# A change to a kernel

A Trainium2 kernel in Tile. Each change is traced through the code before it is run; then its result is given, and at the end why.

## The inputs

From the reference program:

~~~python
D_MODEL = 1024
BATCH = 1
SEQ = 256
DEPTH = 4
N_MIXERS = 3
EPS = 1e-6
D_FF = 2816
CONV_WIDTH = 3
MLA_HEADS = 16
Q_LORA = 256
KV_LORA = 128
QK_NOPE = 64
QK_ROPE = 32
QK_HEAD = QK_NOPE + QK_ROPE
V_HEAD = 64
ROPE_THETA = 10000.0
Q_BLOCK = 128
SG_WIDTH = D_MODEL
SG_GROUPS = 8
SG_CHUNK = 128
N_A = (DEPTH + 2) // 3
N_B = (DEPTH + 1) // 3
N_C = DEPTH // 3
kernel_name = "hybrid_interleaved_macaron_trunk"
_drawn_inputs = setup_inputs
def setup_inputs(seed: int = 0) -> dict:
    key = jax.random.key(seed)
    ks = jax.random.split(key, 24)
    def nrm(k, shape, fan_in):
        return jax.random.normal(k, shape, jnp.float32) * fan_in ** -0.5
    def gain(k, shape):
        return 1.0 + 0.05 * jax.random.normal(k, shape, jnp.float32)
    x = jax.random.normal(ks[0], (BATCH, SEQ, D_MODEL), jnp.float32)
    start = jax.random.randint(ks[1], (BATCH,), 0, 4096, dtype=jnp.int32)
    positions = (start[:, None] + jnp.arange(SEQ, dtype=jnp.int32)[None, :]).astype(jnp.int32)
    return {
        "x": x,
        "positions": positions,
        "norm_g": gain(ks[2], (DEPTH, 3, D_MODEL)),
        "ffn_gate": nrm(ks[3], (DEPTH, 2, D_MODEL, D_FF), D_MODEL),
        "ffn_up": nrm(ks[4], (DEPTH, 2, D_MODEL, D_FF), D_MODEL),
        "ffn_down": nrm(ks[5], (DEPTH, 2, D_FF, D_MODEL), D_FF),
        "conv_w_in": nrm(ks[6], (N_A, D_MODEL, 3 * D_MODEL), D_MODEL),
        "conv_k": nrm(ks[7], (N_A, CONV_WIDTH, D_MODEL), CONV_WIDTH),
        "conv_w_out": nrm(ks[8], (N_A, D_MODEL, D_MODEL), D_MODEL),
        "mla_w_a": nrm(ks[9], (N_B, D_MODEL, Q_LORA + KV_LORA + QK_ROPE), D_MODEL),
        "mla_q_norm": gain(ks[10], (N_B, Q_LORA)),
        "mla_w_uq": nrm(ks[11], (N_B, Q_LORA, MLA_HEADS * QK_HEAD), Q_LORA),
        "mla_kv_norm": gain(ks[12], (N_B, KV_LORA)),
        "mla_w_ukv": nrm(ks[13], (N_B, KV_LORA, MLA_HEADS * (QK_NOPE + V_HEAD)), KV_LORA),
        "mla_q_gain": gain(ks[14], (N_B, QK_HEAD)),
        "mla_k_gain": gain(ks[15], (N_B, QK_HEAD)),
        "mla_w_o": nrm(ks[16], (N_B, MLA_HEADS * V_HEAD, D_MODEL), MLA_HEADS * V_HEAD),
        "sg_w_in": nrm(ks[17], (N_C, D_MODEL, 2 * SG_WIDTH), D_MODEL),
        "sg_v_norm": gain(ks[18], (N_C, SG_WIDTH)),
        "sg_w_s": nrm(ks[19], (N_C, SG_GROUPS, SG_CHUNK, SG_CHUNK), SG_CHUNK),
        "sg_b": 1.0 + 0.1 * jax.random.normal(ks[20], (N_C, SG_GROUPS, SG_CHUNK), jnp.float32),
        "sg_w_out": nrm(ks[21], (N_C, SG_WIDTH, D_MODEL), SG_WIDTH),
    }
def setup_inputs(seed=0):
    import zlib
    import numpy as np
    out = dict(_drawn_inputs(seed))
    spreads = {}
    factors = {'mla_q_norm': 6.496,
     'mla_kv_norm': 4.813,
     'mla_q_gain': 6.925,
     'mla_k_gain': 6.985,
     'sg_v_norm': 12.716,
     'sg_b': 4.614}
    for name, (base, spread) in spreads.items():
        noise = np.random.default_rng([zlib.crc32(name.encode()), seed]).standard_normal(out[name].shape)
        drawn = base * np.exp(spread * noise) if base else spread * noise
        out[name] = __import__('jax').numpy.asarray(drawn.astype(out[name].dtype))
    for name, factor in factors.items():
        out[name] = (out[name] * factor).astype(out[name].dtype)
    return out
~~~

## The kernel

This version passes the check below. Parts that the changes do not touch are left out, as marked.

~~~python
import math
from collections import deque
from contextlib import ExitStack
from fractions import Fraction
import numpy as np
import concourse.bass as bass
import concourse.tile as tile
from concourse import bass_utils, mybir
from concourse._compat import with_exitstack
from concourse.masks import make_identity
F32 = mybir.dt.float32
F32R = mybir.dt.float32r
BF16 = mybir.dt.bfloat16
I32 = mybir.dt.int32
AF = mybir.ActivationFunctionType
ALU = mybir.AluOpType
AX = mybir.AxisListType
PSUM = bass.MemoryType.PSUM
DRAM = bass.MemoryType.DRAM
ET = mybir.EngineType
P = 128
D = 1024
SEQ = 256
NT = SEQ // P
NK = D // P
DFF = 2816
EPS = 1e-6
DEPTH = 4
HEADS = 16
QL, KVL = 256, 128
NOPE, ROPE, VH = 64, 32, 64
QH = NOPE + ROPE
GROUPS = 8
MASKED = -(2.0 ** 100)
UNIT = 1024
N_UNITS = 9
N_RAW = 6
N_SLOTS = 29
N_BIG = 4
N_DRAM = 5
AHEAD = 4
CHAIN_AHEAD = 3
LAG = 4
CLOSE_AT, CLOSE_LAG = 10, 1
H_READ, H_TAKE, SEVENS_READ = 7, 2, 5
SEVENS, RATE, SETUP_RATE = (3, 4), 1.5, 0.8
SEVENS_TAIL = 10
DOWN_TAIL, OUT_TAIL = 12, 4
X_TURN, X_WRITE, X_READ, X_TAKE = 2, 1, 3, 12
IDLE_FIRST, IDLE_DMA, IDLE_PE, IDLE_MLA = 1, 2, 2, 4
K_POOL, K_SUM, K_SCALE, K_TURN, Q_ROPE, Q_TURN, Q_SUM, Q_WAIT = 2, 2, 3, 2, 1, 3, 3, 3
Q_POOL, R_POOL = 2, 0
S_TURN, PV, O_TURN, O_WAIT = (5, 4), 2, 2, (3, 3)
T0_PACE = 2
C_TURN, C_WAIT = 2, 0
U_WAIT = (4, 0)
WARM = (4, 6)
MANUAL = {ET.PE, ET.Activation, ET.DVE, ET.Pool, ET.SP}
FF_CHUNKS = [(c, min(512, DFF - c)) for c in range(0, DFF, 512)]
class Blank:
    def __getattr__(self, _):
        return self
    def __call__(self, *_, **__):
        return self
    def __getitem__(self, _):
        return self
class Weights:
    def __init__(self, nc, raw_pool, pool, matrices, order):
        self.nc, self.raw_pool, self.pool, self.matrices = nc, raw_pool, pool, matrices
        self.rehearsed = order is None
        self.order = order or []
        self.index = {key: n for n, key in enumerate(self.order)}
        self.made = []
        self.half_made = []
        self.loaded = []
        self.held = 0
        self.wanted = 0
    def load(self, upto):
        while len(self.loaded) < min(upto, len(self.order)):
            m, k, n, c0, width, _ = self.order[len(self.loaded)]
            view = self.matrices[m[0]][m[1:]].rearrange("(kt p) n -> p kt n", p=P)[:, k : k + n, c0 : c0 + width]
            raw = self.raw_pool.tile([P, n, width], F32, tag="raw", name=f"raw{len(self.loaded)}")
            self.nc.sync.dma_start(out=raw, in_=view)
            self.loaded.append(raw)
    def make(self):
        u = len(self.made)
        if u == len(self.order):
            return
        _, _, n, _, width, _ = self.order[u]
        self.load(u + 1)
        hi = self.pool.tile([P, n, width], F32R, tag="whi", name=f"whi{u}")
        lo = self.pool.tile([P, n, width], F32R, tag="wlo", name=f"wlo{u}")
        for part in self.parts(u, n):
            self.nc.scalar.activation(hi[:, part], self.loaded[u][:, part], AF.Copy)
        self.made.append((hi, lo, n))
        self.half_made.append((hi, lo, self.loaded[u], u + 1 + N_RAW, self.parts(u, n)))
    def parts(self, u, n):
        return [slice(k, k + 1) for k in range(n)] if u < 2 else [slice(0, n)]
    def complete(self):
        for hi, lo, src, upto, parts in self.half_made:
            for part in parts:
                self.nc.vector.tensor_tensor(out=lo[:, part], in0=src[:, part], in1=hi[:, part].bitcast(F32), op=ALU.subtract)
            self.wanted = max(self.wanted, upto)
        self.half_made.clear()
        self.hold(0)
    def hold(self, by):
        self.held += by
        if not self.held:
            self.load(self.wanted)
    def get(self, key, ahead):
        if self.rehearsed:
            if key not in self.index:
                self.index[key] = len(self.order)
                self.order.append(key)
            return Blank(), Blank(), key[2]
        u = self.index[key]
        for _ in range(2):
            if len(self.made) < min(len(self.order), u + ahead):
                self.make()
        return self.made[u]
@with_exitstack
def trunk(ctx: ExitStack, tc: tile.TileContext, x, positions, norm_g, ffn_gate, ffn_up, ffn_down,
          conv_w_in, conv_k, conv_w_out, mla_w_a, mla_q_norm, mla_w_uq, mla_kv_norm, mla_w_ukv,
          mla_q_gain, mla_k_gain, mla_w_o, sg_w_in, sg_v_norm, sg_w_s, sg_b, sg_w_out, out):
    const = ctx.enter_context(tc.tile_pool(name="const", bufs=1))
    raw_pool = ctx.enter_context(tc.tile_pool(name="raw", bufs=N_RAW))
    sevens_pool = ctx.enter_context(tc.tile_pool(name="sevens", bufs=1))
    w_pool = ctx.enter_context(tc.tile_pool(name="w", bufs=N_UNITS))
    slots = ctx.enter_context(tc.tile_pool(name="slots", bufs=N_SLOTS))
    bigs = ctx.enter_context(tc.tile_pool(name="bigs", bufs=N_BIG))
    small = ctx.enter_context(tc.tile_pool(name="small", bufs=8))
    dram = ctx.enter_context(tc.tile_pool(name="dram", bufs=N_DRAM, space=DRAM))
    banks = ctx.enter_context(tc.tile_pool(name="banks", bufs=8, space=PSUM))
    pools = const, raw_pool, sevens_pool, w_pool, slots, bigs, small, dram, banks
    ins = (x, positions, norm_g, ffn_gate, ffn_up, ffn_down, conv_w_in, conv_k, conv_w_out, mla_w_a, mla_q_norm, mla_w_uq,
           mla_kv_norm, mla_w_ukv, mla_q_gain, mla_k_gain, mla_w_o, sg_w_in, sg_v_norm, sg_w_s, sg_b, sg_w_out, out)
    order = program(Blank(), [Blank()] * len(pools), None, *ins)
    with tc.manual_schedule(engines=MANUAL):
        program(tc.nc, pools, order, *ins)
def program(nc, pools, order, x, positions, norm_g, ffn_gate, ffn_up, ffn_down,
            conv_w_in, conv_k, conv_w_out, mla_w_a, mla_q_norm, mla_w_uq, mla_kv_norm, mla_w_ukv,
            mla_q_gain, mla_k_gain, mla_w_o, sg_w_in, sg_v_norm, sg_w_s, sg_b, sg_w_out, out):
    const, raw_pool, sevens_pool, w_pool, slots, bigs, small, dram, banks = pools
    ids = [0]
    def name(tag):
        ids[0] += 1
        return f"{tag}_{ids[0]}"
    def slot(shape, dtype=F32):
        return slots.tile(shape, dtype, tag="s", name=name("s"))
    def big(shape):
        return bigs.tile(shape, F32, tag="big", name=name("big"))
    def acc():
        return banks.tile([P, 512], F32, tag="bank", name=name("acc"))
    def trp():
        return banks.tile([P, 4, P], F32, tag="bank", name=name("tr"))
    def tiny(n, tag, bufs=4):
        return small.tile([P, n], F32, tag=tag, name=name(tag), bufs=bufs)
    def fixed(shape, tag, dtype=F32):
        return const.tile(shape, dtype, tag=tag, name=tag)
    turn = [0]
    put_off = []
    def later(turns, fn):
        ids[0] += 1
        put_off.append((turn[0] + turns, ids[0], fn))
    def run_due():
        due = sorted(p for p in put_off if p[0] <= turn[0])
        for p in due:
            put_off.remove(p)
        for p in due:
            p[2]()
    matrices = {
        "gate": ffn_gate, "up": ffn_up, "down": ffn_down, "conv_in": conv_w_in, "conv_out": conv_w_out, "w_a": mla_w_a,
        "w_ukv": mla_w_ukv, "w_uq": mla_w_uq, "w_o": mla_w_o, "sg_in": sg_w_in, "sg_out": sg_w_out}
    W = Weights(nc, raw_pool, w_pool, matrices, order)
    in_chain = [False] * NT
# ... lines 176 to 180 left out
    def unit(t, m, k, n, c0, width):
        copy = 0
        if own[t]:
            own[t] -= 1
            copy = 1
        return W.get((m, k, n, c0, width, copy), AHEAD if not any(in_chain) else CHAIN_AHEAD)
    xs = [fixed([P, D], f"x{t}") for t in range(NT)]
    ident = fixed([P, P], "ident")
    ident_r = fixed([P, P], "ident_r", F32R)
    neg_half = fixed([P, 4], "neg_half")
    half = fixed([P, 1], "half")
    causal_r = fixed([P, P], "causal_r", F32R)
    n_rows = [DEPTH * 3 * NK, 2 * 3 * NK + GROUPS + QL // P + KVL // P + 2]
    C_CONV, C_SGB, C_QN, C_KVN, C_QG, C_KG = 0, 48, 56, 58, 59, 60
    columns = [fixed([P, n], f"columns{i}") for i, n in enumerate(n_rows)]
    rows = [slot([P, P]) for _ in range(2)]
    def make_columns(n):
        tr = trp()
        nc.tensor.transpose(tr[:, 0, : n_rows[n]], rows[n][: n_rows[n]], ident[: n_rows[n], : n_rows[n]])
        nc.vector.tensor_copy(out=columns[n], in_=tr[:, 0, : n_rows[n]])
    def column(at, n=1):
        return columns[1][:, at : at + n]
    def start():
        nc.sync.dma_start(out=xs[0][:, : D // 2], in_=x[0, :P, : D // 2])
        nc.scalar.dma_start(out=rows[0][: n_rows[0]], in_=norm_g.rearrange("i j (k p) -> (i j k) p", p=P))
        nc.sync.dma_start(out=xs[0][:, D // 2 :], in_=x[0, :P, D // 2 :])
        W.load(2)
        for t in range(1, NT):
            nc.sync.dma_start(out=xs[t], in_=x[0, t * P : (t + 1) * P, :])
        if order is not None:
            make_identity(nc, ident)
        nc.gpsimd.memset(neg_half, -0.5)
        nc.gpsimd.memset(half, 0.5)
        nc.vector.tensor_copy(out=ident_r, in_=ident)
        warm = acc()
        scrap = tiny(1, "scrap", 1)
        def warm_up(n):
            for _ in range(n):
                nc.tensor.matmul(warm, lhsT=ident_r, rhs=ident_r.unsqueeze(1).broadcast_to([P, 4, P]), start=True, stop=True)
        warm_up(WARM[0])
        later(3, lambda: warm_up(WARM[1]))
        later(4, lambda: nc.vector.tensor_copy(out=scrap, in_=warm[:, :1]))
        make_columns(0)
        for n in range(2, 5):
            later(n, W.make)
        nc.gpsimd.memset(rows[1], 0.0)
        at = 0
        for src in (conv_k.rearrange("a w (k p) -> (a w k) p", p=P), sg_b[0], mla_q_norm.rearrange("o (k p) -> (o k) p", p=P),
                    mla_kv_norm, mla_q_gain, mla_k_gain):
            nc.gpsimd.dma_start(out=rows[1][at : at + src.shape[0], : src.shape[1]], in_=src)
            at += src.shape[0]
        later(40, lambda: make_columns(1))
        causal = slot([P, P])
        nc.gpsimd.memset(causal, 0.0)
        nc.gpsimd.affine_select(out=causal, in_=causal, compare_op=ALU.is_ge, fill=MASKED, base=0,
                                pattern=[[-1, P]], channel_multiplier=1)
        later(41, lambda: nc.vector.tensor_copy(out=causal_r, in_=causal))
    def split(src, shape):
        hi, lo = slot(shape, F32R), slot(shape, F32R)
        nc.scalar.activation(hi, src, AF.Copy)
        nc.vector.tensor_tensor(out=lo, in0=src, in1=hi.bitcast(F32), op=ALU.subtract)
        return hi, lo
    def transposed(parts):
        tr = trp()
        for n, part in enumerate(parts):
            nc.tensor.transpose(tr[: part.shape[-1], n, :], part, ident)
        return tr
    def lhs_of(src, n):
        tr = transposed([src[:, k * P : (k + 1) * P] for k in range(n)])
        return split(tr[:, :n, :], [P, n, P])
    class Turned:
        def __init__(self, z, n):
            self.n = n
            self.d = dram.tile([4, 32, 4, n, 32], F32, tag="turn", name=name("turn"))
            later(1, lambda: nc.sync.dma_start(out=self.d.rearrange("i a j k b -> (i a) j k b"), in_=z))
        def read(self):
            self.y = (big if self.n > 4 else slot)([P, 4, self.n, 32])
            for j in range(4):
                nc.sync.dma_start(out=self.y[32 * j : 32 * j + 32], in_=self.d[:, :, j].rearrange("i a k b -> a i k b"))
        def take(self, k):
            m = min(4, self.n - k)
            hi, lo = slot([P, m, P], F32R), slot([P, m, P], F32R)
            src = self.y[:, :, k : k + m].rearrange("p i k b -> p k i b")
            nc.scalar.activation(hi.rearrange("p k (i b) -> p k i b", b=32), src, AF.Copy)
            nc.vector.tensor_tensor(out=lo.rearrange("p k (i b) -> p k i b", b=32), in0=src,
                                    in1=hi.bitcast(F32).rearrange("p k (i b) -> p k i b", b=32), op=ALU.subtract)
            return hi, lo
    def products(banks, a, k, w, wk, cols, first, last):
        ah, al, wh, wl = a[0], a[1], w[0], w[1]
        for ps, c in zip(banks, cols):
            nc.tensor.matmul(ps, lhsT=ah[:, k, :], rhs=wh[:, wk, c], start=first, stop=False)
            nc.tensor.matmul(ps, lhsT=ah[:, k, :], rhs=wl[:, wk, c], start=False, stop=False)
        for ps, c in zip(banks, cols):
            nc.tensor.matmul(ps, lhsT=al[:, k, :], rhs=wh[:, wk, c], start=False, stop=last)
    def linear(t, a, m, c0, width, n_kt, ps=None, k0=0, k1=None):
        ps = ps or acc()
        k = k0
        while k < (k1 or n_kt):
            w = unit(t, m, k, UNIT // width, c0, width)
            for j in range(w[2]):
                products([ps[:, :width]], a[(k + j) // 4], (k + j) % 4, w, j, [slice(0, width)], k + j == 0, k + j == n_kt - 1)
            k += w[2]
            if k < n_kt:
                yield
        return ps
    def linear_group(t, a, parts, width, n_kt):
        ps = [acc() for _ in parts]
        for k0 in range(0, n_kt, n_kt // 2):
            for n, (m, c0, done) in enumerate(parts):
                yield from linear(t, a, m, c0, width, n_kt, ps[n], k0, k0 + n_kt // 2)
                if k0:
                    done(ps[n])
                    yield
    def rows_into_x(t, a, m, ks, tail, factor, then):
        ps = [acc(), acc()]
        cols = [slice(0, 512), slice(512, 1024)]
        for n, k in enumerate(ks[: len(ks) - tail]):
            products(ps, a(k), k % 4, unit(t, m, k, 1, 0, D), 0, cols, n == 0, False)
            yield
        for h in range(2):
            for n in range(len(ks) - tail, len(ks), 2):
                k = ks[n]
                w = unit(t, m, k, 2, 512 * h, 512)
                for j in range(2):
                    products([ps[h]], a(k + j), (k + j) % 4, w, j, [cols[0]], n + j == 0, n + j == len(ks) - 1)
                if n < len(ks) - 2:
                    yield
            residual(t, ps[h], h, factor)
            if then is not None:
                prepare_x(t, h, min(X_TAKE, tail) if tail > OUT_TAIL and not h else X_TAKE, *then)
            else:
                (nc.sync, nc.scalar)[h].dma_start(out=out[0, t * P : (t + 1) * P, 512 * h : 512 * h + 512], in_=x_half(t, h))
            if h == 0:
                yield
        in_chain[t] = True
    def power(src, bias, scale, width, tag):
        m = tiny(width, "ms")
        nc.gpsimd.tensor_scalar(m, src, scale, bias, op0=ALU.mult, op1=ALU.add)
        r = tiny(width, tag)
        nc.gpsimd.tensor_tensor(out=r, in0=m, in1=neg_half[:, :width], op=ALU.pow)
        return r
# ... lines 322 to 324 left out
    def square_sum(src):
        ss = tiny(1, "ss", 8)
        junk = slot([P, src.shape[-1]], BF16)
        nc.scalar.activation(junk, src, AF.Square, accum_out=ss)
        return ss
    def square_x(t, h):
        sums_of_x[t][h] = square_sum(x_half(t, h))
    def factor(sums):
        total, m = tiny(1, "total"), tiny(1, "ms")
        nc.gpsimd.tensor_tensor(out=total, in0=sums[0], in1=sums[1], op=ALU.add)
        nc.gpsimd.tensor_scalar(m, total, 1.0 / D, EPS, op0=ALU.mult, op1=ALU.add)
        r, rms = tiny(1, "rstd", 8), tiny(1, "rms", 8)
        nc.gpsimd.tensor_tensor(out=r, in0=m, in1=neg_half[:, :1], op=ALU.pow)
        nc.gpsimd.tensor_tensor(out=rms, in0=m, in1=half, op=ALU.pow)
        return r, rms
    def x_half(t, h):
        return xs[t][:, h * 512 : (h + 1) * 512]
    def residual(t, ps, h, factor):
        part = x_half(t, h)
        if factor == 1.0:
            nc.vector.tensor_tensor(out=part, in0=ps, in1=part, op=ALU.add)
        else:
            nc.vector.scalar_tensor_tensor(out=part, in0=ps, scalar=factor, in1=part, op0=ALU.mult, op1=ALU.add)
    def gain_at(i, which, h):
        g0 = (i * 3 + which) * NK + 4 * h
        return columns[0][:, g0 : g0 + 4]
    def prepare_x(t, h, turns, i, which, halves_by_dma, evened):
        g = gain_at(i, which, h)
        lhs[t][h] = None
        src = x_half(t, h)
        def take(y):
            xg = slot([P, 4, P])
            for k in range(4):
                nc.scalar.activation(xg[:, k, :].rearrange("p (i b) -> p i b", b=32), y[:, :, k], AF.Copy, scale=g[:, k : k + 1])
            lhs[t][h] = split(xg, [P, 4, P]) + (xg,)
        later(1, lambda: square_x(t, h))
        if evened:
            src = slot([P, 512])
            nc.vector.tensor_scalar(src, x_half(t, h), scales[t][0], None, op0=ALU.mult)
        if halves_by_dma[h]:
            turn_half(src, take, turns)
        else:
            later(X_TURN, lambda: turn_by_pe(t, h, g, src))
    def turn_half(src, take, turns):
        z = slot([P, 4, 4, 32])
        nc.vector.transpose(z.rearrange("p j k b -> p k j b"), src.rearrange("p (k j b) -> p k j b", j=4, b=32))
        d = dram.tile([4, 32, 4, 4, 32], F32, tag="xturn", name=name("xturn"))
        y = slot([P, 4, 4, 32])
        def write():
            W.hold(1)
            nc.sync.dma_start(out=d.rearrange("i a j k b -> (i a) j k b"), in_=z)
        def read():
            for j in range(4):
                nc.sync.dma_start(out=y[32 * j : 32 * j + 32], in_=d[:, :, j].rearrange("i a k b -> a i k b"))
            W.hold(-1)
        later(X_WRITE, write)
        later(X_READ, read)
        later(turns, lambda: take(y))
    def turn_by_pe(t, h, g, src):
        tr = transposed([src[:, k * P : (k + 1) * P] for k in range(4)])
        xg = slot([P, 4, P])
        nc.vector.tensor_tensor(out=xg, in0=tr, op=ALU.mult, in1=g.unsqueeze(2).broadcast_to([P, 4, P]))
        lhs[t][h] = split(xg, [P, 4, P]) + (xg,)
    class Lhs:
        def __init__(self, t):
            self.t = t
        def __getitem__(self, h):
            assert lhs[self.t][h] is not None, (self.t, h)
            return lhs[self.t][h]
    def normed(t, idle, evened=False):
        for _ in range(idle):
            yield
        in_chain[t] = False
        r, rms = factor(sums_of_x[t])
        last, scales[t] = scales[t], (r, rms)
        if evened:
            r = tiny(1, "evened", 8)
            nc.gpsimd.tensor_tensor(out=r, in0=scales[t][0], in1=last[1], op=ALU.mult)
        return Lhs(t), r
    def ffn(t, i, j, shared, then):
        with_sevens = i + j > 0
        seven = SEVENS if with_sevens else ()
        a, r = yield from normed(t, IDLE_FIRST if i + j == 0 else (IDLE_DMA, IDLE_PE)[j], with_sevens)
        shared["r", t] = r
        if t == NT - 1 and seven:
            lanes.append(sevens(i, j, seven, shared, blocks_of[i, j]))
        gate, up, down = (("gate", i, j), ("up", i, j), ("down", i, j))
        plain = [n for n in range(len(FF_CHUNKS)) if n not in seven]
        ks = [k for n in plain + list(seven) for k in range(4 * n, 4 * n + FF_CHUNKS[n][1] // P)]
        tail = SEVENS_TAIL if seven else DOWN_TAIL
        full = len(ks) - tail
        hs = [None] * len(FF_CHUNKS)
        sg = [None] * len(FF_CHUNKS)
        z = []
        def gate_done(n, ps):
            w = FF_CHUNKS[n][1]
            sg[n] = slot([P, w])
            nc.scalar.activation(sg[n], ps[:, :w], AF.Silu, scale=r)
        def up_done(n, ps):
            w = FF_CHUNKS[n][1]
            at = plain.index(n)
            if at % 2 == 0:
                nk = sum(FF_CHUNKS[m][1] for m in plain[at : at + 2]) // P
                z[:] = [(big if nk > 4 else slot)([P, 4, nk, 32]), 0, []]
            h = slot([P, w])
            nc.vector.scalar_tensor_tensor(out=h, in0=ps[:, :w], scalar=r, in1=sg[n], op0=ALU.mult, op1=ALU.mult)
# ... lines 431 to 434 left out
            z[2].append((n, k0))
            if at % 2 == 1 or at == len(plain) - 1:
                rec = Turned(z[0], z[1])
                for m, k0 in z[2]:
# ... lines 439 to 452 left out
        def read(n):
            rec, k0 = shared["rec", t, n]
            if k0 == 0:
                rec.read()
        def take(n):
            rec, k0 = shared["rec", t, n]
            hs[n] = rec.take(k0)
        events = {}
        first = sum(FF_CHUNKS[n][1] for n in plain) // 64
        for n in range(len(FF_CHUNKS)):
            k = ks.index(4 * n)
            at = first + (k if k < full else full + (k - full) // 2)
            events.setdefault(at - (SEVENS_READ if n in seven else H_READ), []).append(lambda n=n: read(n))
            events.setdefault(at - H_TAKE, []).append(lambda n=n: take(n))
        if seven and t == 0:
            events.setdefault(CLOSE_AT, []).append(lambda: follow(CLOSE_LAG))
        for at, _ in enumerate(body()):
# ... lines 470 to 472 left out
    def follow(turns):
        t = int(turns > lag[0])
        pause[t] += abs(turns - lag[0])
        lag[0] = turns
    blocks_of = {}
    buffers = {"21": 0, "11": 1, "12": 2, "22": 3}
    def next_buffers():
        buffers.update({"11": buffers["21"], "12": buffers["11"], "22": buffers["12"], "21": buffers["22"]})
    def block_of(i, j, n, m, name_, onto=None):
        row, col = int(name_[0]) - 1, int(name_[1]) - 1
        c0 = FF_CHUNKS[n][0] + 256 * col
        view = matrices[m][i, j].rearrange("(kt p) n -> p kt n", p=P)[:, 4 * row : 4 * row + 4, c0 : c0 + 256]
        if onto is not None:
            nc.gpsimd.dma_start(out=onto, in_=view, accum_op=ALU.add)
            return onto
        raw = sevens_pool.tile([P, 4, 256], F32, tag=f"block{buffers[name_]}", name=name("block"))
        nc.gpsimd.dma_start(out=raw, in_=view)
        return raw
    def load_first(i, j, every):
        raws = blocks_of[i, j] = {}
        for n, block in enumerate(("21", "11", "12", "22")):
            def load(block=block):
                raws[block] = block_of(i, j, SEVENS[0], "gate", block)
            later(1 + every * n, load)
    def sevens(i, j, chunks, shared, first):
        (a11, a12), (a21, a22) = lhs[0], lhs[1]
        units = [(n, m) for n in chunks for m in ("gate", "up")]
        raws = [first] + [{} for _ in units[1:]]
        def load(u, *names):
            for name_ in names:
                if u < len(units):
                    raws[u][name_] = block_of(i, j, *units[u], name_)
        forms = {}
        def combine(x, y, op):
            f = slot([P, 4, P])
            nc.vector.tensor_tensor(out=f, in0=x, in1=y, op=op)
            return f
        def high(key, src, pool, shape):
            hi, lo = (pool.tile(shape, F32R, tag=tag, name=name(tag)) for tag in ("whi", "wlo")) if pool else (slot(shape, F32R), slot(shape, F32R))
            nc.scalar.activation(hi, src, AF.Copy)
            forms[key] = hi, lo, src
        def low(key):
            hi, lo, src = forms[key]
            nc.vector.tensor_tensor(out=lo, in0=src, in1=hi.bitcast(F32), op=ALU.subtract)
        forms_of_x = {}
        def form(key, x, y, op):
            forms_of_x[key] = combine(x, y, op)
            return forms_of_x[key]
        def high_x(key):
            high(key, forms_of_x[key], None, [P, 4, P])
        right = ("11", "11", "11", "21", "12", "11", "22")
        added = (None, "12", "22", None, "22", "21", None)
        last = 7 * len(units) - 1
        def sum_of(s):
            u, q = divmod(s, 7)
            if s > last:
                return
            to = raws[u][right[q]]
            if q in (4, 5):
                block_of(i, j, *units[u], added[q], to)
            else:
                nc.vector.tensor_tensor(out=to, in0=to, in1=raws[u][added[q]], op=ALU.add)
        def high_of(s):
            if s <= last:
                high(s, raws[s // 7][right[s % 7]], w_pool, [P, 4, 256])
        s1 = form("s1", a21[2], a22[2], ALU.subtract)
        yield
        yield
        s2 = form("s2", s1, a11[2], ALU.subtract)
        high_x("s1")
        high_of(0)
        yield
        yield
        low("s1")
        form("s3", a11[2], a21[2], ALU.subtract)
        high_x("s2")
        yield
# ... lines 550 to 555 left out
        low("s2")
        form("s4", a12[2], s2, ALU.add)
        high_of(1)
        yield
# ... lines 560 to 563 left out
        outs = [None, None]
        def snapshot(ps):
            v = slot([P, 256])
            nc.scalar.activation(v, ps[:, :256], AF.Copy)
            return v
        def add(to, ps, v, op):
            nc.vector.tensor_tensor(out=to, in0=ps[:, :256], in1=v, op=op)
        r = [shared["r", t] for t in range(NT)]
        def gate_halves(y, z, u2, vs):
            def first():
                nc.scalar.activation(vs[1][:, :256], y[:, :256], AF.Silu, scale=r[1])
            def second():
                add(vs[0][:, 256:], z, u2, ALU.subtract)
            def third():
                nc.scalar.activation(vs[1][:, 256:], vs[1][:, 256:], AF.Silu, scale=r[1])
                nc.scalar.activation(vs[0], vs[0], AF.Silu, scale=r[0])
                gates[:] = vs
            return [first, second, third]
        def up_halves(y, z, u2, vs, n, sg):
            def times_gate(t, cols, src):
                nc.vector.scalar_tensor_tensor(out=vs[t][:, cols], in0=src, scalar=r[t], in1=sg()[t][:, cols], op0=ALU.mult, op1=ALU.mult)
            def turn_over(t):
                zt = slot([P, 4, 4, 32])
                nc.vector.transpose(zt.rearrange("p j k b -> p k j b"), vs[t].rearrange("p (k j b) -> p k j b", j=4, b=32))
                shared["rec", t, n] = Turned(zt, 4), 0
            def first():
                times_gate(1, slice(0, 256), y[:, :256])
            def second():
                add(vs[0][:, 256:], z, u2, ALU.subtract)
            def third():
                times_gate(1, slice(256, 512), vs[1][:, 256:])
                turn_over(1)
            def fourth():
                times_gate(0, slice(0, 512), vs[0])
                turn_over(0)
            return [first, second, third, fourth]
        for s in range(last + 1):
            u, q = divmod(s, 7)
            if q == 1:
                v1 = snapshot(y)
            elif q == 3:
                v2 = snapshot(y)
            elif q == 4:
                vs = [slot([P, 512]) for _ in range(NT)]
                add(vs[0][:, :256], x, v1, ALU.add)
            elif q == 5:
                v3 = snapshot(y)
            if s + 1 <= last:
                low(s + 1)
            if (s + 2) % 7 in (1, 2):
                sum_of(s + 2)
            if (s + 2) % 7 == 1:
                sum_of(s + 5)
            if (s + 2) % 7 == 3:
                sum_of(s + 4)
            if q == 3:
                next_buffers()
                load(u + 1, "11")
            if q == 4:
                load(u + 1, "12", "22")
            if q == 5:
                load(u + 1, "21")
            if pending:
                pending.pop(0)()
            yield
            if q == 0:
                y = acc()
            elif q == 1:
                z = acc()
            elif q == 3:
                x = acc()
            ps = (y, z, y, x, y, y, z)[q]
            left = (a11, forms["s1"], forms.get("s2"), a12, forms.get("s3"), a22, forms.get("s4"))
            ah, al, wh, wl = left[q][0], left[q][1], forms[s][0], forms[s][1]
            for k in range(4):
                for n, (f, w) in enumerate(((ah, wh), (ah, wl), (al, wh))):
                    nc.tensor.matmul(ps[:, :256], lhsT=f[:, k, :], rhs=w[:, k, :], start=q in (0, 1, 3) and k + n == 0, stop=k == 3 and n == 2,
                                     skip_group_check=True)
            del forms[s]
            if q == 5:
                add(vs[1][:, 256:], z, v3, ALU.subtract)
            high_of(s + 2)
            if s == 0:
                low("s3")
                high_x("s4")
            if s == 1:
                low("s4")
            if q == 6:
                if u % 2 == 0:
                    pending += gate_halves(y, z, v2, vs)
                else:
                    pending += up_halves(y, z, v2, vs, chunks[u // 2], lambda: gates)
            yield
        while pending:
            pending.pop(0)()
            yield
        follow(LAG)
    def conv(t, i, ia, shared, then):
        a, r = yield from normed(t, IDLE_DMA)
        ms = [None] * 2
        def convolved(j, z):
            zp = transposed([z[:, k * P : (k + 1) * P] for k in range(4)])
            zT = slot([P, 4, P + 2])
            if t == 0:
                nc.vector.memset(zT[:, :, 0:2], 0.0)
            else:
                nc.vector.tensor_copy(out=zT[:, :, 0:2], in_=shared["z", t - 1, j][:, :, P : P + 2])
            nc.scalar.activation(zT[:, :, 2 : P + 2], zp, AF.Copy)
            shared["z", t, j] = zT
            cv = slot([P, 4, P])
            for k in range(4):
                taps = [column(C_CONV + (3 * ia + w) * NK + 4 * j + k) for w in range(3)]
                nc.vector.tensor_scalar(cv[:, k, :], zT[:, k, 0:P], taps[0], None, op0=ALU.mult)
                for w in (1, 2):
                    nc.vector.scalar_tensor_tensor(out=cv[:, k, :], in0=zT[:, k, w : w + P], scalar=taps[w],
                                                   in1=cv[:, k, :], op0=ALU.mult, op1=ALU.add)
            shared["cv", t, j] = cv
        def gated(j, bs):
            bT = transposed([bs[:, k * P : (k + 1) * P] for k in range(4)])
            m = slot([P, 4, P])
            nc.vector.tensor_tensor(out=m, in0=bT, in1=shared["cv", t, j], op=ALU.mult)
            ms[j] = split(m, [P, 4, P])
        cs = [None] * 2
        def c_done(j, ps):
            cs[j] = slot([P, 512])
            nc.scalar.activation(cs[j], ps, AF.Copy, scale=r)
        def h_done(j, ps):
            z = slot([P, 512])
            nc.vector.scalar_tensor_tensor(out=z, in0=ps, scalar=r, in1=cs[j], op0=ALU.mult, op1=ALU.mult)
            later(4, lambda: convolved(j, z))
        def b_done(j, ps):
            bs = slot([P, 512])
            nc.scalar.activation(bs, ps, AF.Copy, scale=r)
            later(3, lambda: gated(j, bs))
        w_in = ("conv_in", ia)
        parts = ((c_done, D), (h_done, 2 * D), (b_done, 0))
        yield from linear_group(t, a, [(w_in, c, lambda ps, f=f: f(0, ps)) for f, c in parts], 512, NK)
        if t == 0:
            load_first(i, 1, 6)
        for f, c in parts:
            f(1, (yield from linear(t, a, w_in, c + 512, 512, NK)))
            yield
# ... lines 706 to 708 left out
    def prepare_spatial(ic):
        def load():
            for j in range(2):
                g = slot([P, 512])
                nc.gpsimd.dma_start(out=g, in_=sg_v_norm[ic, 512 * j : 512 * j + 512].partition_broadcast(P))
                sg_gain.append(g)
                ws = slot([P, 4, P])
                nc.gpsimd.dma_start(out=ws, in_=sg_w_s[ic, 4 * j : 4 * j + 4].rearrange("g t s -> t g s"))
                later(10 + j, lambda j=j, ws=ws: mask(j, ws))
        def mask(j, ws):
            wm = slot([P, 4, P])
            nc.gpsimd.affine_select(out=wm, in_=ws, compare_op=ALU.is_ge, fill=0.0, base=0,
                                    pattern=[[0, 4], [-1, P]], channel_multiplier=1)
            later(6, lambda: turn_over(j, wm))
        def turn_over(j, wm):
            tr = transposed([wm[:, k, :] for k in range(4)])
            sg_wT[j] = slot([P, 4, P])
            nc.scalar.activation(sg_wT[j], tr, AF.Copy)
        later(70, load)
    def spatial(t, i, ic, _, then):
        a, r = yield from normed(t, IDLE_DMA)
        vs, sums = [], []
        def v_done(v):
            vv = slot([P, 512])
            nc.scalar.activation(vv, v, AF.Gelu_apprx_tanh, scale=r)
            vs.append(vv)
            sums.append(square_sum(vv))
            if len(vs) == 2:
                rv.append(factor(sums)[0])
                for j in range(2):
                    later(3 + j, lambda j=j: normal(j))
# ... lines 740 to 742 left out
        def normal(j):
            vn = slot([P, 512])
            nc.vector.scalar_tensor_tensor(out=vn, in0=vs[j], scalar=rv[0], in1=sg_gain[j], op0=ALU.mult, op1=ALU.mult)
            later(2, lambda: mix(j, vn))
        def mix(j, vn):
            mp = acc()
            for k in range(4):
                nc.tensor.matmul(mp[:, k * P : (k + 1) * P], lhsT=sg_wT[j][:, k, :], rhs=vn[:, k * P : (k + 1) * P],
                                 start=True, stop=True)
            mx = slot([P, 4, P])
            nc.vector.tensor_tensor(out=mx, in0=mp.rearrange("p (k n) -> p k n", n=P), op=ALU.add,
                                    in1=column(C_SGB + 4 * j, 4).unsqueeze(2).broadcast_to([P, 4, P]))
            mixed[j] = mx
        def gated(j, m):
            ms[j] = lhs_of(m, 4)
        us = [None] * 2
        def u_done(j, ps):
            us[j] = slot([P, 512])
            nc.scalar.activation(us[j], ps, AF.Gelu_apprx_tanh, scale=r)
            later(U_WAIT[j], lambda: u_mixed(j))
        def u_mixed(j):
            m = slot([P, 512])
            nc.vector.tensor_tensor(out=m, in0=us[j], in1=mixed[j].rearrange("p k n -> p (k n)"), op=ALU.mult)
            later(2, lambda: gated(j, m))
# ... lines 767 to 775 left out
    def prepare_rope():
        eng = nc.gpsimd
        H = ROPE // 2
        inv_freq = const.tile([P, H], F32, tag="inv_freq", name="inv_freq")
# ... lines 780 to 782 left out
        pos_i = const.tile([P, NT], I32, tag="pos_i", name="pos_i")
        nc.gpsimd.dma_start(out=pos_i, in_=positions[0].rearrange("(t p) -> p t", p=P), allow_slow_non_contiguous=True)
        pos = const.tile([P, NT], F32, tag="pos", name="pos")
        eng.tensor_copy(out=pos, in_=pos_i)
        n_el = NT * H
        def t_():
            return small.tile([P, n_el], F32, tag="rope", name=name("rope"), bufs=12)
# ... lines 790 to 792 left out
        MAGIC = 1.5 * 2.0 ** 23
        def rounded(src, scale):
            y = t_()
            eng.tensor_scalar(y, src, scale, MAGIC, op0=ALU.mult, op1=ALU.add)
            z = t_()
            eng.tensor_scalar(z, y, MAGIC, None, op0=ALU.subtract)
            return z
        def fma(a, c, b):
            y = t_()
            eng.tensor_scalar(y, a, float(c), None, op0=ALU.mult)
            z = t_()
            eng.tensor_tensor(out=z, in0=y, in1=b, op=ALU.add)
            return z
# ... lines 806 to 811 left out
        PI_F = Fraction("3.14159265358979323846264338327950288419716939937510582097494459")
# ... lines 813 to 836 left out
        LIM = 3.1415925
        def wrapped(src, offset):
            y = t_()
            eng.tensor_scalar(y, src, offset, 1.0, op0=ALU.add, op1=ALU.mult)
            k = rounded(y, 1.0 / two_pi)
            y = fma(k, -float(p1), y)
            y = fma(k, -float(p2), y)
            z = t_()
            eng.tensor_scalar(z, y, LIM, -LIM, op0=ALU.min, op1=ALU.max)
            return z
        return wrapped(th, 0.0), wrapped(th, math.pi / 2)
    def prepare_mla(ib):
        H = ROPE // 2
        got = {}
        def angles():
            nc.gpsimd.tensor_tensor(out=qk_gain, in0=column(C_QG + ib), in1=column(C_KG + ib), op=ALU.mult)
            nc.gpsimd.memset(qk_gain[NOPE:QH], 1.0)
            for n, src in (("q", mla_q_gain), ("k", mla_k_gain)):
                got[n] = fixed([P, ROPE], n + "_pe")
                nc.gpsimd.dma_start(out=got[n], in_=src[ib, NOPE:].partition_broadcast(P))
            got["angles"] = prepare_rope()
        def circular():
            for n, src in zip(("sin", "cos"), got["angles"]):
                got[n] = fixed([P, NT, H], n)
                nc.scalar.activation(got[n].rearrange("p t h -> p (t h)"), src, AF.Sin)
        def fill():
            halves = (slice(0, H), slice(H, ROPE))
            for n in "qk":
                cc, ss = tables[n]
                for t in range(NT):
                    for h in range(2):
                        nc.gpsimd.tensor_tensor(out=cc[:, t, halves[h]], in0=got["cos"][:, t, :], in1=got[n][:, halves[h]], op=ALU.mult)
                        nc.gpsimd.tensor_tensor(out=ss[:, t, halves[h]], in0=got["sin"][:, t, :], in1=got[n][:, halves[1 - h]], op=ALU.mult)
                    nc.gpsimd.tensor_scalar(ss[:, t, :H], ss[:, t, :H], -1.0, None, op0=ALU.mult)
# ... lines 871 to 873 left out
    def rope_into(dst, src, table, t, n):
        H = ROPE // 2
        cc, ss = table
        u, v = (small.tile([P, n, ROPE], F32, tag=f"ro{n}", name=name("ro"), bufs=4) for _ in range(2))
        eng = (nc.vector, nc.gpsimd)[R_POOL]
        eng.tensor_tensor(out=u[:, :, :H], in0=src[:, :, H:], in1=ss[:, t, :H].unsqueeze(1).broadcast_to([P, n, H]), op=ALU.mult)
        eng.tensor_tensor(out=u[:, :, H:], in0=src[:, :, :H], in1=ss[:, t, H:].unsqueeze(1).broadcast_to([P, n, H]), op=ALU.mult)
        nc.vector.tensor_tensor(out=v, in0=src, in1=cc[:, t, :].unsqueeze(1).broadcast_to([P, n, ROPE]), op=ALU.mult)
        nc.vector.tensor_tensor(out=dst, in0=v, in1=u, op=ALU.add)
    def mla(t, i, ib, shared, then):
# ... lines 884 to 889 left out
        for _ in range(C_TURN):
# ... lines 891 to 904 left out
        for _ in range(1 + C_WAIT):
# ... lines 906 to 924 left out
        def reduced(ss, sq):
            if sq is not None:
                nc.vector.tensor_reduce(out=ss, in_=sq, axis=AX.X, op=ALU.add)
            return ss
        def keys(b, w):
            ps = acc()
            products([ps], c, 0, w, 0, [slice(512 * (b % 2), 512 * (b % 2) + 512)], True, True)
            kv = slot([P, 4, NOPE + VH])
            nc.scalar.activation(kv, ps.rearrange("p (h d) -> p h d", d=NOPE + VH), AF.Copy, scale=rkv)
            kv_parts.append(kv)
            sq = head_squares(kv, NOPE, K_POOL)
            later(K_SUM, lambda: keys_sum(kv, sq))
        def keys_sum(kv, sq):
            ss = reduced(*sq)
            m = tiny(4, "msk")
            nc.gpsimd.tensor_scalar(m, ss, 1.0 / QH, base, op0=ALU.mult, op1=ALU.add)
            rk = tiny(4, "rk")
            nc.gpsimd.tensor_tensor(out=rk, in0=m, in1=neg_half, op=ALU.pow)
            later(K_SCALE, lambda: keys_scaled(kv, rk))
        def keys_scaled(kv, rk):
            kn = slot([P, 4, QH])
            nc.vector.tensor_tensor(out=kn[:, :, :NOPE], in0=kv[:, :, :NOPE],
                                    in1=rk.unsqueeze(2).broadcast_to([P, 4, NOPE]), op=ALU.mult)
            nc.vector.tensor_tensor(out=kn[:, :, NOPE:], in0=kr.unsqueeze(1).broadcast_to([P, 4, ROPE]),
                                    in1=rk.unsqueeze(2).broadcast_to([P, 4, ROPE]), op=ALU.mult)
            later(K_TURN, lambda: keys_turned(kn))
        def keys_turned(kn):
            tr = transposed([kn[:, k, :] for k in range(4)])
            y = slot([QH, 4, P])
            nc.scalar.activation(y, tr[:QH], AF.Copy)
            kT.append(y)
        def queries(b, w):
            ps = acc()
            for k in range(2):
                products([ps[:, :384]], c, 1 + k, w, k, [slice(0, 384)], k == 0, k == 1)
            q = slot([P, 4, QH])
            nc.scalar.activation(q, ps[:, :384].rearrange("p (h d) -> p h d", d=QH), AF.Copy, scale=rq)
            sq = head_squares(q, QH, Q_POOL)
            later(Q_ROPE, lambda: rope_into(q[:, :, NOPE:], q[:, :, NOPE:], tables["q"], t, 4))
            later(Q_SUM, lambda: queries_sum(b, sq))
            later(Q_TURN, lambda: queries_turned(q))
        def queries_sum(b, sq):
            ss = reduced(*sq)
            m = tiny(4, "msk")
            nc.gpsimd.tensor_scalar(m, ss, QH * EPS, None, op0=ALU.add)
            nc.gpsimd.tensor_tensor(out=fs[:, 4 * b : 4 * b + 4], in0=m, in1=neg_half, op=ALU.pow)
        def queries_turned(q):
            tr = transposed([q[:, k, :] for k in range(4)])
            y = slot([QH, 4, P])
            nc.scalar.activation(y, tr[:QH], AF.Copy, scale=qk_gain[:QH])
            qT.append(y)
        for b in range(4):
# ... lines 977 to 980 left out
        for b in range(4):
            queries(b, unit(t, ("w_uq", ib), 0, 2, 384 * b, 384))
            yield
        for _ in range(Q_WAIT):
# ... lines 985 to 1009 left out
        def values(h0, p):
            b8 = h0 // 8
            if h0 % 8 == 0:
                banks[b8] = acc()
            ops = banks[b8]
            tr = transposed([p[:, i, kb, :] for i in range(per) for kb in range(n_kb)])
            pT = slot([P, 4, P])
            nc.vector.tensor_copy(out=pT, in_=tr)
            later(PV, lambda: times_v(h0, pT, ops))
        def times_v(h0, pT, ops):
            b8 = h0 // 8
            for i in range(per):
                h = h0 + i
                for kb in range(n_kb):
                    nc.tensor.matmul(ops[:, (h % 8) * VH : (h % 8 + 1) * VH], lhsT=pT[:, i * n_kb + kb, :],
                                     rhs=shared["v", kb][h // 4][:, h % 4, NOPE:], start=(kb == 0), stop=(kb == n_kb - 1))
            if h0 % 8 + per == 8:
                rs = tiny(8, "rs")
                nc.vector.reciprocal(out=rs, in_=sums[:, 8 * b8 : 8 * b8 + 8])
                o = slot([P, 8, VH])
                nc.vector.tensor_tensor(out=o, in0=ops.rearrange("p (h d) -> p h d", d=VH),
                                        in1=rs.unsqueeze(2).broadcast_to([P, 8, VH]), op=ALU.mult)
                later(O_TURN, lambda: finish(b8, o))
        def finish(b8, o):
            os_[b8] = lhs_of(o.rearrange("p h d -> p (h d)"), 4)
        if t == 0:
            load_first(i, 1, 4)
        for h0 in range(0, HEADS, per):
            p = scores(h0)
            later(S_TURN[t], lambda h0=h0, p=p: values(h0, p))
            for _ in range(1 if t else T0_PACE):
                yield
        for _ in range(O_WAIT[t]):
            yield
        yield from rows_into_x(t, lambda k: os_[k // 4], ("w_o", ib), range(NK), OUT_TAIL, 1.0, then)
    kinds = {"ffn": (ffn, None), "conv": (conv, None), "mla": (mla, prepare_mla), "spatial": (spatial, prepare_spatial)}
    blocks = []
    counts = [0, 0, 0]
    for i in range(DEPTH):
        kind = i % 3
        blocks += [("ffn", i, 0), (("conv", "mla", "spatial")[kind], i, counts[kind]), ("ffn", i, 1)]
        counts[kind] += 1
    shareds = [{} for _ in blocks]
    def stream(t):
        for h in range(2):
            yield
            turn_by_pe(t, h, gain_at(0, 0, h), x_half(t, h))
            later(1, lambda h=h: square_x(t, h))
        for n, (kind, i, j) in enumerate(blocks):
            if t == 0 and n + 1 < len(blocks):
                prepare = kinds[blocks[n + 1][0]][1]
                if prepare:
                    prepare(blocks[n + 1][2])
            then = None
            if n + 1 < len(blocks):
                next_kind, next_i, next_j = blocks[n + 1]
                if next_kind == "ffn":
                    then = (next_i, 2 * next_j, (n % 3 == 2, True), True)
                else:
                    then = (next_i, 1, (True, next_kind != "mla"), False)
            yield from kinds[kind][0](t, i, j, shareds[n], then)
    start()
    streams = [stream(t) for t in range(NT)]
    live = [True] * NT
    def advance(t):
        W.complete()
        live[t] = next(streams[t], "end") != "end"
        turn[0] += 1
        run_due()
        if lanes:
            beside()
    def beside():
        if not all(half_ is not None for tile_ in lhs for half_ in tile_):
            return
        credit[0] += RATE if started[0] else SETUP_RATE
        while lanes and credit[0] >= 1:
            credit[0] -= 1
            if next(lanes[0], "end") == "end":
                lanes.pop()
                credit[0], started[0] = 0.0, False
    for _ in range(LAG):
# ... lines 1091 to 1097 left out
    while put_off:
        turn[0] += 1
        run_due()
    return W.order
_INS = ["x", "positions", "norm_g", "ffn_gate", "ffn_up", "ffn_down", "conv_w_in", "conv_k", "conv_w_out",
        "mla_w_a", "mla_q_norm", "mla_w_uq", "mla_kv_norm", "mla_w_ukv", "mla_q_gain", "mla_k_gain", "mla_w_o",
        "sg_w_in", "sg_v_norm", "sg_w_s", "sg_b", "sg_w_out"]
_OUT = (1, SEQ, D)
def kernel(**inputs):
# ... lines 1107 to 1109 left out
    for name in _INS:
        a = np.ascontiguousarray(inputs[name])
        arrays[f"in_{name}_dram"] = a
        args.append(nc.dram_tensor(f"in_{name}_dram", a.shape, mybir.dt.from_np(a.dtype), kind="ExternalInput").ap())
    args.append(nc.dram_tensor("out_dram", _OUT, F32, kind="ExternalOutput").ap())
# ... lines 1115 to 1119 left out
~~~

## The check

Each version is built for the chip and then run in the instruction-level simulator with its race detector on. The run must end, and the outputs must be finite and agree with the reference within bounds. A version can fail by a data race, a semaphore race, a deadlock, NaN or inf, wrong values, a read of memory that it has not written, or a refusal by the build. The simulator fills memory that was never written with NaN and refuses most reads of bytes that still belong to an earlier tile. Tile gives a tile its slot at its first write; tiles of one tag take their slots in the order in which the code first writes them, while other ready work may be reordered; a deadlock over slots is found when the kernel is built. The race detector takes semaphore waits and drains, with what follows from them, as order. Queue order serves between TensorE's matmuls and transposes, except in the row-tile case below; on another engine it does not order a compute instruction's write after an earlier compute instruction's read, whatever the distance. It also counts as data races, when nothing orders them, two engines on one PSUM bank and 32-partition quadrant, reads included; two matmuls from different row tiles of one tiling mode into one bank and quadrant; and two Pool instructions in which different Q7 cores both read or both write the same 16 partitions, the cores being counted from each operand's start partition. A wait on an engine's compute instruction covers its earlier compute instructions. Most reads of SBUF or PSUM bytes last written under another tensor's name are refused, padding included.

## Change 1, to the kernel above

~~~diff
--- before.py
+++ after.py
@@ -80,7 +80,8 @@
             m, k, n, c0, width, _ = self.order[len(self.loaded)]
             view = self.matrices[m[0]][m[1:]].rearrange("(kt p) n -> p kt n", p=P)[:, k : k + n, c0 : c0 + width]
             raw = self.raw_pool.tile([P, n, width], F32, tag="raw", name=f"raw{len(self.loaded)}")
-            self.nc.sync.dma_start(out=raw, in_=view)
+            for part in self.parts(len(self.loaded), n):
+                self.nc.sync.dma_start(out=raw[:, part], in_=view[:, part])
             self.loaded.append(raw)
     def make(self):
         u = len(self.made)
@@ -91,7 +92,10 @@
         hi = self.pool.tile([P, n, width], F32R, tag="whi", name=f"whi{u}")
         lo = self.pool.tile([P, n, width], F32R, tag="wlo", name=f"wlo{u}")
         for part in self.parts(u, n):
-            self.nc.scalar.activation(hi[:, part], self.loaded[u][:, part], AF.Copy)
+            if self.order[u][0][0] == "w_uq":
+                self.nc.vector.tensor_copy(out=hi[:, part], in_=self.loaded[u][:, part])
+            else:
+                self.nc.scalar.activation(hi[:, part], self.loaded[u][:, part], AF.Copy)
         self.made.append((hi, lo, n))
         self.half_made.append((hi, lo, self.loaded[u], u + 1 + N_RAW, self.parts(u, n)))
     def parts(self, u, n):
@@ -103,6 +107,11 @@
             self.wanted = max(self.wanted, upto)
         self.half_made.clear()
         self.hold(0)
+    def complete_first_part(self):
+        if self.half_made:
+            hi, lo, src, _, parts = self.half_made[0]
+            part = parts.pop(0)
+            self.nc.vector.tensor_tensor(out=lo[:, part], in0=src[:, part], in1=hi[:, part].bitcast(F32), op=ALU.subtract)
     def hold(self, by):
         self.held += by
         if not self.held:
@@ -203,6 +212,7 @@
     def start():
         nc.sync.dma_start(out=xs[0][:, : D // 2], in_=x[0, :P, : D // 2])
         nc.scalar.dma_start(out=rows[0][: n_rows[0]], in_=norm_g.rearrange("i j (k p) -> (i j k) p", p=P))
+        W.load(1)
         nc.sync.dma_start(out=xs[0][:, D // 2 :], in_=x[0, :P, D // 2 :])
         W.load(2)
         for t in range(1, NT):
@@ -380,10 +390,12 @@
         later(X_WRITE, write)
         later(X_READ, read)
         later(turns, lambda: take(y))
-    def turn_by_pe(t, h, g, src):
+    def turn_by_pe(t, h, g, src, between=None):
         tr = transposed([src[:, k * P : (k + 1) * P] for k in range(4)])
         xg = slot([P, 4, P])
         nc.vector.tensor_tensor(out=xg, in0=tr, op=ALU.mult, in1=g.unsqueeze(2).broadcast_to([P, 4, P]))
+        if between:
+            between()
         lhs[t][h] = split(xg, [P, 4, P]) + (xg,)
     class Lhs:
         def __init__(self, t):
@@ -606,8 +618,9 @@
             elif q == 4:
                 vs = [slot([P, 512]) for _ in range(NT)]
                 add(vs[0][:, :256], x, v1, ALU.add)
+                vz = snapshot(z)
             elif q == 5:
-                v3 = snapshot(y)
+                nc.vector.tensor_tensor(out=vs[1][:, 256:], in0=vz, in1=y[:, :256], op=ALU.subtract)
             if s + 1 <= last:
                 low(s + 1)
             if (s + 2) % 7 in (1, 2):
@@ -640,8 +653,6 @@
                     nc.tensor.matmul(ps[:, :256], lhsT=f[:, k, :], rhs=w[:, k, :], start=q in (0, 1, 3) and k + n == 0, stop=k == 3 and n == 2,
                                      skip_group_check=True)
             del forms[s]
-            if q == 5:
-                add(vs[1][:, 256:], z, v3, ALU.subtract)
             high_of(s + 2)
             if s == 0:
                 low("s3")
@@ -1039,6 +1050,9 @@
             later(S_TURN[t], lambda h0=h0, p=p: values(h0, p))
             for _ in range(1 if t else T0_PACE):
                 yield
+    def first_unit():
+        W.make()
+        W.complete_first_part()
         for _ in range(O_WAIT[t]):
             yield
         yield from rows_into_x(t, lambda k: os_[k // 4], ("w_o", ib), range(NK), OUT_TAIL, 1.0, then)
@@ -1053,7 +1067,7 @@
     def stream(t):
         for h in range(2):
             yield
-            turn_by_pe(t, h, gain_at(0, 0, h), x_half(t, h))
+            turn_by_pe(t, h, gain_at(0, 0, h), x_half(t, h), first_unit if t + h == 0 else None)
             later(1, lambda h=h: square_x(t, h))
         for n, (kind, i, j) in enumerate(blocks):
             if t == 0 and n + 1 < len(blocks):
~~~

### Trace

**1. The hunks in order.**
- `load`: one DMA per part into the same "raw" tile; parts are single k rows for units 0 and 1, the whole tile otherwise.
- `make`: for "w_uq" units, `hi` is written by `nc.vector.tensor_copy` instead of ScalarE.
- `complete_first_part`: new method; pops a part of the first `half_made` entry and writes that part of `lo`.
- `start`: `W.load(1)` before the second half of xs[0].
- `turn_by_pe`: new argument `between`, called after `xg` is written.
- `sevens`: `vz = snapshot(z)` at q 4; at q 5 a VectorE subtract `vz - y`; the old `v3` and the subtract after the q 5 matmuls are removed.
- A `def first_unit():` with two statements, inserted near the end of `mla`.
- `stream`: passes `first_unit` for t = 0, h = 0.

**2. Split loads.** Unit 0 is a gate unit with width 512, so n = 1024/512 = 2, and `parts(0, 2)` gives slices 0:1 and 1:2. `raw[:, part]` and `view[:, part]` both have shape [128, 1, 512]; together they cover the tile. Unit 2 gets `[slice(0, n)]`, the earlier single DMA. The index `len(self.loaded)` is the unit number before the append. `W.load(1)` then `W.load(2)` loads units 0 and 1 once each, because the loop counts `loaded`. This is sound.

**3. w_uq on VectorE.** Source is fp32 SBUF, destination F32R SBUF; `nc.vector.tensor_copy(out=ident_r, in_=ident)` has the same form. `complete` subtracts `hi.bitcast(F32)` on VectorE afterwards. That is a same-engine read after write, and the Trainium skill's Vector page says the pipeline drain alone does not make it safe; a semaphore is needed. Tile tracks the access to `hi` and emits it. Numerically, lo = src - hi whatever rounding hi received.

**4. sevens.** Does z hold the same thing at q 4 as after q 5? The bank list is `(y, z, y, x, y, y, z)`: z is written at q 1 and next at q 6. So `snapshot(z)` at q 4 takes product 1, as the old subtract after q 5 did. Is y the same? The old `v3` was read at the top of q 5, before the q 5 matmuls; the new subtract reads y at that same spot. The result, z - y, is unchanged. VectorE has one PSUM input (y) and one SBUF input (`vz`), within the rule of one PSUM tensor input. `vs[1][:, 256:]` is complete before `gate_halves`, appended at q 6. The old code held one [P, 256] slot over the matmuls; the new one holds `vz` from q 4 to q 5. Growth is negligible.

**5. Where does `first_unit` end?** The header `def first_unit():` is at four spaces, the level of `def mla`. Its body is at eight spaces: `W.make()`, `W.complete_first_part()`, and then the context lines, also at eight spaces: `for _ in range(O_WAIT[t]):` with its `yield` inside, and `yield from rows_into_x(...)`. So the old tail of `mla` now belongs to `first_unit`, and `mla` stops after the loop over `h0`.

**6. Consequence inside `turn_by_pe`.** `first_unit` contains `yield`, so it is a generator function. `between()` builds a generator that nothing iterates. Neither `W.make` nor `complete_first_part` runs, and the unbound names `t`, `os_`, `ib`, `then` are never evaluated. Unit 0 is therefore made on demand by `get`, which calls `make` up to twice. Nothing fails here; the name exists at program level before `start()`.

**7. Consequence in `mla`.** It is still a generator through its other yields. After the last `scores(h0)` it returns. Three things vanish for i = 1: the w_o product into x (`residual`), `prepare_x` for the next ffn (new `lhs`, new `sums_of_x`), and `in_chain[t] = True`. The rehearsal omits w_o in the same way, so `order` stays consistent. Could the assertion in `Lhs.__getitem__` stop it? `prepare_x` is what sets `lhs[t][h] = None`; it is not called, so the tuples prepared for `mla` remain and the assertion holds.

**8. What does the next ffn use?** `normed` takes `factor(sums_of_x[t])` from the old sums and `Lhs(t)` returns the old tuples. The ffn (1, 1) reads hi and lo in `linear`, and `sevens` reads `a21[2]`, `a22[2]`, `a11[2]`, `a12[2]`, the xg tiles. So each (t, h) keeps hi, lo and xg alive: 2 × 2 × 3 = 12 slots of tag "s", held from before `mla` until the seven-product lane ends. In the passing code the tuples lose their last reader within `mla`, once its input projections are done.

**9. Do 29 slots suffice?** A tile gives its slot back only after all its accessors. Around the start of tile 1's attention these are also live: `kv_parts`, four per tile, read by `times_v` through `shared["v", kb]` for kb 0 and 1, which is 8; `qT`, 4; `kT`, 4 for tile 1 and presumably another 4 for tile 0 (the use in `scores` is left out). That makes 12 + 8 + 4 + 4 = 28 without tile 0's keys and 32 with them. Attention adds `pT` and `o`; `queries` adds its q; the next ffn of tile 0, LAG turns ahead, adds `sg`, h and more.

**10. Does that stall?** First writes of tag "s" follow code order, and the engines are under `manual_schedule`, so their queues follow code order. A new slot tile in tile 1's attention must wait for a release. Releases of the 12 depend on matmuls and subtractions of ffn (1, 1) written later, behind the waiting instruction on its engine or behind work that needs its tile. The kT and v releases depend on later heads, which need p and pT slots. The wait closes a cycle, which the build would report. The exact peak depends on left-out lines (`scores`, `head_squares`, the middle of `mla`).

**11. If the slots did suffice.** x would lack the attention output for layer 1, and ffn (1, 1) would run on the un-evened pre-attention lhs. Everything stays finite and far from the reference, so wrong values would be certain.

**12. Weighing.** The split loads, VectorE copy and sevens rewrite hold up. The misplaced definition removes the output projection of `mla`. A pass is practically excluded. The build comes before any run, and twelve stale operand slots on top of the attention's working set exceed 29 by the count above; a slot deadlock is the expected first failure, with wrong values the alternative.

Verdict before the run: it deadlocks (chance of passing: 2 in 100).

### Result

The version deadlocked.

~~~text
DeadlockException: Deadlock detected!
Tile s_1046_6761 (needed by I-6762, InstTensorTensor from kernel.py::957) is waiting for a slot of tag 's' of pool 'slots' (bufs=29); all of that tag's slots are held by s_1011_6677, s_1018_6697, s_1025_6715, s_1033_6729, s_1035_6736, s_1042_6756, s_1044_6759, s_885_6302, s_886_6307, s_887_6308, s_893_6344, s_894_6346, s_895_6347, s_896_6362, s_897_6367, s_898_6368, s_910_6403, s_911_6405, s_912_6406, s_921_6475, s_922_6476, s_939_6522, s_948_6550, s_956_6567, s_964_6585, s_965_6586, s_984_6624, s_991_6637, s_994_6644.
Tile raw215_6809 (needed by I-6810, InstDMACopy from kernel.py::84) is waiting for a slot of tag 'raw' of pool 'raw' (bufs=6); all of that tag's slots are held by raw209_6445, raw210_6529, raw211_6531, raw212_6576, raw213_6691, raw214_6750.
If the tiles on a line above must be live at the same time, raise bufs= for their tag or give some of them another tag.
  line 1129, in kernel: with tile.TileContext(nc) as tc:
~~~

## Trying a fix

Step 5 found it. In the message, s_885 to s_887, s_893 to s_898 and s_910 to s_912 match step 8's twelve slots; s_1046 is the `kn` of `keys_scaled`, ahead of the attention of step 10. `mla` needs its tail back, and `first_unit` its own two statements.

~~~diff
--- before.py
+++ after.py
@@ -1051,7 +1051,4 @@
             for _ in range(1 if t else T0_PACE):
                 yield
-    def first_unit():
-        W.make()
-        W.complete_first_part()
         for _ in range(O_WAIT[t]):
             yield
@@ -1065,4 +1062,7 @@
         counts[kind] += 1
     shareds = [{} for _ in blocks]
+    def first_unit():
+        W.make()
+        W.complete_first_part()
     def stream(t):
         for h in range(2):
~~~

The `mla` tail again projects into x and prepares fresh operands, so the twelve old slots are released. `first_unit` becomes a plain function and now really runs: unit 0 is made one turn earlier, four units exist by turn 4, within 9 weight and 6 raw slots, and `complete` writes the remaining part of `lo`. In the rehearsal `order` is still empty there, so both calls do nothing. The `vz` slot in later layers is the main remaining risk, a small one. Chance of passing: 88 in 100.

The patched version passed the check.

The pass confirms that restoring the `mla` tail cures the fault; the patched version was not run on a chip. `first_unit` is kept and now runs, so no part of the change is given up. Its split loads, VectorE copy and `sevens` rewrite passed together. The four units by turn 4 count the call in `first_unit` and the three `later(n, W.make)` calls; what `get` adds by then depends on left-out lines. The cause's "match step 8's twelve slots" is an inference from runs of three numbers: the message names no writing line for them.

## Why change 1 failed

In Python, indentation decides which function owns a line, and a `yield` in a body makes a call only build a generator. Here the check's slot rule turns the loss into a deadlock: the old operands hold their slots for readers in ffn (1, 1), and those stand behind the tile that waits, since tiles of one tag are first written in code order and the engines' queues, under `manual_schedule`, follow code order too. Before the change the tail stood inside `mla`, whose `prepare_x` set `lhs[t][h] = None` and later fresh tuples, so the old operands were not read again.

On a chip. The build stops while the instructions are being ordered, so no program exists and nothing reaches a chip.

The trace in hindsight. Step 5 decided it, by reading the indentation; steps 6 to 8 followed the consequences correctly, but for two details. Step 6 says that `get` makes unit 0 on demand, while `later(n, W.make)` in `start` makes it at turn 2, before the first `get`. Step 8 holds all 12 slots until the lane ends, while the `xg` tiles have their last reader in the forms before the products, and the products do not read the hi and lo of `a21`.

Steps 9 and 10 reached the exhausted tag, but the tally (28 or 32) rested partly on left-out lines; the message confirms that "s" runs out and that the build deadlocks, not the tally, and adds a wait for "raw" that the trace did not foresee. The place named there, tile 1's attention, is wrong: the waiting line is in `keys_scaled`, where keys are prepared before that tile's `scores`, and the message does not say for which tile.

Step 11's wrong values were not run; the patched version restores the tail, so lacks that fault. Steps 2 to 4 found no fault, and the patched version keeps those three parts and passes.

To carry over. When a diff inserts a `def` above existing lines, check by indentation which following context lines fall into its body, and whether a `yield` there turns a plain call into an object nobody iterates. Then list what the truncated function no longer replaces, since operands kept for a later reader hold their slots.
